# A change to a kernel

A Trainium2 kernel in raw Bass. Each change is traced through the code before it is run; then its result is given, and at the end why.

## The inputs

From the reference program:

~~~python
D_MODEL = 1024
BATCH = 1
SEQ = 256
DEPTH = 1
GLA_HEADS = 4
GLA_DK = 128
GLA_DV = 256
GLA_RANK = 16
GLA_TAU = 16.0
GLA_CHUNK = 64
GLA_QK = GLA_HEADS * GLA_DK
GLA_V = GLA_HEADS * GLA_DV
SGU_GROUPS = 8
SGU_CH = D_MODEL // SGU_GROUPS
SGU_W = SGU_GROUPS * SGU_CH
SGU_CHUNK = 128
PEER_HEADS = 8
PEER_NKEYS = 128
PEER_NEXP = PEER_NKEYS * PEER_NKEYS
PEER_DQ = 256
PEER_TOPK = 16
PEER_BLOCK = 128
EPS = 1e-6
IN_SIZES = (GLA_QK, GLA_QK, GLA_V, GLA_V, GLA_RANK, SGU_W, SGU_W, D_MODEL, D_MODEL)
IN_WIDTH = sum(IN_SIZES)
IN_SPLITS = [int(s) for s in np.cumsum(IN_SIZES)[:-1]]
DEPTH_2 = 2
GRID_W = 64
CTX_LEN = 256
ROPE_THETA = 10000.0
Q_BLOCK = 128
MLA_HEADS = 4
MLA_Q_RANK = 256
MLA_KV_RANK = 128
MLA_NOPE = 64
MLA_ROPE = 32
MLA_V = 64
DIFF_HEADS = 4
DIFF_QK = 32
DIFF_V = 2 * DIFF_QK
GQA_HEADS = 8
GQA_KV_HEADS = 2
GQA_DIM = 64
GQA_GROUP = GQA_HEADS // GQA_KV_HEADS
MIX_WIDTH = MLA_HEADS * MLA_V + DIFF_HEADS * DIFF_V + GQA_HEADS * GQA_DIM
def setup_inputs(seed=0):
    out = dict(first_inputs(seed))
    for name, value in second_inputs(seed + 1).items():
        if name != "x":
            out[name + "_2"] = value
    return out
def setup_inputs(seed=0):
    import zlib
    import numpy as np
    out = dict(_drawn_inputs(seed))
    spreads = {}
    factors = {'b_ada': 4.124,
     'norm1_w': 8.0,
     'w_alpha_up': 2.741,
     'b_alpha': 8.0,
     'gla_norm_w': 8.0,
     'sgu_ln_w': 8.0,
     'sgu_ln_b': 8.0,
     'sgu_b': 8.0,
     'norm2_w': 8.0,
     'peer_w_q': 8.0,
     'peer_keys1': 8.0,
     'peer_keys2': 8.0,
     'peer_down': 8.0,
     'peer_up': 8.0,
     'final_norm_w': 2.899,
     'g_attn_pre_2': 2.919,
     'g_mla_q_2': 8.0,
     'g_mla_kv_2': 6.572,
     'lambda_q2_2': 4.18,
     'lambda_k2_2': 7.059,
     'g_diff_sub_2': 24.616,
     'g_gqa_q_2': 8.0,
     'g_gqa_k_2': 8.0,
     'g_ffn_post_2': 2.893,
     'g_attn_post_2': 4.615,
     'lambda_q1_2': 8.0,
     'lambda_k1_2': 8.0}
    for name, (base, spread) in spreads.items():
        noise = np.random.default_rng([zlib.crc32(name.encode()), seed]).standard_normal(out[name].shape)
        drawn = base * np.exp(spread * noise) if base else spread * noise
        out[name] = __import__('jax').numpy.asarray(drawn.astype(out[name].dtype))
    for name, factor in factors.items():
        out[name] = (out[name] * factor).astype(out[name].dtype)
    return out
~~~

## The kernel

This version passes the check below. Parts that the changes do not touch are left out, as marked.

~~~python
import itertools
from contextlib import ExitStack
import numpy as np
import concourse.bass as bass
from concourse import mybir
ALU = mybir.AluOpType
ACT = mybir.ActivationFunctionType
AX = mybir.AxisListType
F32 = mybir.dt.float32
F32R = mybir.dt.float32r
U32 = mybir.dt.uint32
P = 128
# ... lines 13 to 20 left out
NF = 22
# ... lines 22 to 41 left out
        self.known, self.bank, self.counting = {}, {}, True
# ... lines 43 to 56 left out
    def at(self, *key):
        return self.known.get(key, ("start", 1)) if self.counting else self.known[key]
class Engine:
    def __init__(self, e, name, points):
        self.e, self.name, self.points = e, name, points
        self.stage, self.own, self.passed = "start", None, {}
    def wait_ge(self, *at):
        for p in at:
            if p is not None and self.passed.get(p[0], 0) < p[1]:
                self.passed[p[0]] = p[1]
                self.e.wait_ge(self.points.sem(p[0]), p[1])
# ... lines 68 to 70 left out
        self.own = (name, self.points.count[name])
        return sem, by
STAGE = {
    "sil": "mod", "sil2": "mod", "sil3": "mod", "mods": "mod", "A1": "mod", "A2": "mod",
    "norm_a": "norm", "norm_b": "norm", "nT": "norm",
# ... lines 76 to 82 stand in the diff
}
def chunk_keys(step):
    kind, a = step[0], step[1:]
    halves = lambda *k, n=1024: [k + ((c * n, (c + 1) * n),) for c in range(2)]
    if kind == "ada":
# ... lines 88 to 125 left out
def qkv_diff_first(l, s):
    t = (l, s, "a")
    first = [("nT", t, i, k) for i in range(2) for k in range(2)] + [("pj", l, s, 1), ("pj", l, s, 2), ("rd", l, s)]
# ... lines 129 to 145 left out
UNITS = make_units()
def head_of(n):
    return UNITS[n][1] + {1: 0, 0: 4, 2: 8}[UNITS[n][0]]
def attend_steps(l, s):
    out = []
    for n in range(48):
        now = ((n,) if n < 24 else (n, n + 1) if n % 2 == 0 else ()) if n < 40 else ()
        out += [("as", l, s, m) for m in now] + [("nm", l, s, n - 2)] * (2 <= n < 42)
        values = [("av", l, s, head_of(n - 6))] if 6 <= n < 46 and UNITS[n - 6][2:] == (1, 1) else []
# ... lines 155 to 167 left out
def ffn_steps(l, s):
    out = []
    for j in range(NF + LAG):
        out += [("fh", l, s, j, 0)] * (j < NF) + [("fz", l, s, j - 1)] * (1 <= j <= NF)
        out += [("fh", l, s, j, 1), ("fs", l, s, j)] * (j < NF) + [("fy", l, s, j - LAG)] * (j >= LAG)
# ... lines 173 to 179 stand in the diff
    ta, tb = sum(ca), sum(cb)
    out, i, j, da, db = [], 0, 0, 0.0, 0.0
# ... lines 182 to 191 left out
def make_plan():
    first, l0, l1 = ("ada",), ("ada2", 0), ("ada2", 1)
    fill = ada_steps(first, range(16, 48)) + [("A2",)]
    late = ada_steps(l0, range(16)) + [("mods", 0, "a")] + ada_steps(l0, range(16, 48))
    last = ada_steps(l1, range(48))
    plan = [("sil",)] + ada_steps(first, range(6)) + [("norm_a", "h1")] + ada_steps(first, range(6, 12))
    plan += [("norm_b", "h1")] + ada_steps(first, range(12, 16)) + [("A1",), ("mix_in",)]
    plan += [("nT", "h1", i, k) for i in range(2) for k in range(2)] + [("alr",)]
    plan += [("qk", j) for j in range(4)] + [("z",)]
    mix = []
    for j in range(4):
        mix += [("v", j), ("decay", j)]
    mix += [("sv", 0), ("decay", 4), ("sv", 1), ("decay", 5), ("sv", 2), ("sv", 3)]
    mix += [("ktT", i) for i in range(2)] + [("su", 0), ("ln", 0)] + [("AT", i) for i in range(2)]
# ... lines 206 to 213 stand in the diff
        if step[0] == "gb":
            plan.append(("merge", step[1]))
        if step[0] in among and step != ("gb", 3):
            n = among[step[0]][step[1]]
# ... lines 218 to 225 stand in the diff
    early = [("pe", j, q) for j in range(NA) for q in range(4)]
    def soon(k, parts=4):
        got, early[:] = early[:k * parts], early[k * parts:]
        return got
    plan += [("top_in",), ("norm_a", "h2"), ("norm_b", "h2")]
    plan += [("nT", "h2", i, k) for i in range(2) for k in range(2)]
# ... lines 232 to 249 left out
    peer = [("pm", SEQ[0])]
    def tile(kind, k, given):
        return [(kind, SEQ[k])] if given else []
    for k in range(P + LAG):
        kept = k < NA
        peer += tile("pl", k + 2, k + 2 < NA) + tile("pd", k, NA <= k < P)
        peer += tile("pm", k + 1, k + 1 < NA) + tile("ph", k - 1, NA < k <= P)
        peer += tile("pu", k - LAG, k >= LAG)
        peer += tile("ph", k, kept) + tile("pm", k, NA <= k < P)
        peer += [("sil2", 0)] * (k == 2) + [("sil3", 0)] * (k == 6)
        peer += take(k >= 10 and (k % 5 == 0 if k < NA else k > 102 or k % 2 == 0))
# ... lines 261 to 267 stand in the diff
    rows, rows1 = attend_steps(0, 0), attend_steps(0, 1)
    mla, mla1 = rows.index(("as", 0, 0, 16)), rows1.index(("as", 0, 1, 16))
    first, others, heads = qkv_diff_first(0, 0)
    gqa = rows.index(("as", 0, 0, 24))
    plan += weave(chain + first, weave(others1, rows1[:mla1]) + rows1[mla1:])
    plan += [("vt", 0)] + weave(others, rows[:mla]) + weave(heads, rows[mla:gqa]) + rows[gqa:-16] + [("gB", 0, 1, "a"), ("sil2", 1)] + rows[-16:]
    out0, out1, pre1 = out_steps(0, 0), out_steps(0, 1), pre_steps(0, 1)
    plan += out0[:1] + out1[:3] + [("sil3", 1)] + out1[3:] + out0[2:3] + pre1[:2] + out0[3:4] + pre1[2:]
    side = weave(ffn_steps(0, 1), last[:24])
    plan += weave(out0[1:2] + out0[4:] + pre_steps(0, 0), side[:-14]) + side[-14:] + [("mods", 1, "a")]
# ... lines 278 to 291 stand in the diff
for _step in PLAN:
    _keys = chunk_keys(_step)
    CHUNKS[_step] = list(range(len(ORDER), len(ORDER) + len(_keys)))
    ORDER += _keys
IS_SPLIT = [k[0] not in ("ada", "ada2") for k in ORDER]
# ... lines 297 to 301 left out
def program(nc, dram, out_d, xs_d, as_d, vec_d, T):
    with ExitStack() as st:
        T.begin(nc, st)
        def sb(name, words, dt=F32, where=st):
            return where.enter_context(nc.sbuf_tensor(name, [P, words], dt))
        def v2(ap, a):
# ... lines 308 to 316 stand in the diff
        R = sb("R", 28672, where=over)
        over.close()
        MH, ML = sb("MH", 2048, F32R), sb("ML", 2048, F32R)
        sb("behind", 28672 - 4096)
# ... lines 321 to 329 left out
        ident, iota = con["ident"], con["iota"]
# ... lines 331 to 384 left out
        qT, kT, vt = room(1024), room(1024), room(2048)
# ... lines 386 to 393 left out
        S = [room(1024) for _ in range(3)]
        o = room(2048)
        qd, ki, kt, xn = z, eA, la, big
# ... lines 397 to 399 left out
        gB1 = lnw
# ... lines 401 to 408 left out
        IF = room(512)
# ... lines 410 to 445 left out
        QS = {}
# ... lines 447 to 517 left out
        def row(l, s, n):
# ... lines 519 to 521 left out
        NORM = {
# ... lines 523 to 538 left out
        for step in PLAN:
# ... lines 540 to 556 left out
        def sync_program(e):
            sp = Engine(e, "sp", T)
            for n, key in enumerate(ORDER):
                if n >= NRAW:
                    if IS_SPLIT[n - NRAW]:
                        sp.wait_ge(T.at("hi", n - NRAW), T.at("lo", n - NRAW))
                    else:
                        sp.wait_ge(T.at("times", n - NRAW))
                e.dma_start(raw(n), source(key)).then_inc(*T.up(f"raw{n % NRAW}", 16, [("raw", n)]))
            out3 = out_d.rearrange("b (i p) d -> p (b i) d", p=P)
            for i in range(2):
                sp.wait_ge(T.at("x3" if i else "x3a", 1, 0, "f"))
# ... lines 569 to 571 left out
        def gpsimd_program(e):
# ... lines 573 to 581 left out
            def sil():
# ... lines 583 to 585 left out
                pool.wait_ge(T.at("cons"))
            def sil2(l):
                if l == 0:
                    pool.wait_ge(T.at("full", ("g", 63)), T.at("kept", NA - 3), T.at("hl", ("peer", NA - 2)),
                                 T.at("hl", ("peer", NA - 1)))
                else:
                    pool.wait_ge(T.at("out", ("dT", 0, 0)), T.at("vm", 0), T.at("vec", 0))
                load(f"crow2_{l}", crow2, dram["rows"][5760:7808].partition_broadcast(P))
            def norm(t):
                ss, r, _ = ss_of(t)
# ... lines 596 to 612 left out
            def ln(n):
# ... lines 614 to 617 left out
            def top_in():
                pool.wait_ge(T.at("x1", 3), T.at("full", ("wout", 3)))
                load("keys", keys, dram["keys"][:, :])
                e.dma_start(xs_d[:, :], X).then_inc(*T.up("d_xs", 16, [("saved",)]))
            def turn_rows(l):
                pool.wait_ge(T.at("out", ("vt", l)))
                n = turned_mod[l].shape[1]
                if l == "peer":
                    e.dma_start(vec_d[1, 160:168, :], vec_at[l][0:n, :]).then_inc(*T.up("d_peer", 16, [("vec", "peer")]))
# ... lines 627 to 630 left out
            def row_of(key, dst):
                l, a = VECS[key]
                pool.wait_ge(*[T.at("vec", "peer")] if key == "peer" else [T.at("vm", l), T.at("vec", l)])
# ... lines 634 to 636 left out
            def gB(l, s, k):
                pool.wait_ge(T.at("full", ("av", l, s, 5)) if k == "a" else T.at("scaled", ("op", l, s, 3)))
# ... lines 639 to 643 left out
            def c_in():
                pool.wait_ge(T.at("mul", ("peer", 99)), T.at("saved"))
# ... lines 646 to 650 left out
            def nT(t, i, k):
                if (i, k) == (1, 1) and t[2:] == ("a",):
                    l, s = t[:2]
                    q = QS[(l, s)]
                    pool.wait_ge(T.at("hT", t, 1), T.at("full", ("nT", t, 1, 1)))
# ... lines 656 to 664 left out
            def an_a(l, s, k):
# ... lines 666 to 676 left out
        def scalar_program(e):
# ... lines 678 to 684 left out
            def split_hi(n):
# ... lines 686 to 688 left out
                if k >= NSPL:
                    act.wait_ge(T.at("used", SPLITS[k - NSPL]))
# ... lines 691 to 695 left out
            def spread(key, dst):
                act.wait_ge(T.at("full", key))
                A(dst, ps(*key), ACT.Copy, ("out", key), key)
# ... lines 699 to 701 left out
            def sil_():
                e.dma_start(crow, dram["rows"][4736:5760].partition_broadcast(P)).then_inc(*T.up("d_crow", 16, [("crow_in",)]))
                e.dma_start(cols[:, :], dram["cols"][:, :]).then_inc(*T.up("d_cols", 16, [("cols",)]))
                e.dma_start(cons[:, :], dram["cons"][:, :]).then_inc(*T.up("d_cons", 16, [("cons",)]))
# ... lines 706 to 710 left out
            def norm_a(t):
# ... lines 712 to 714 left out
                act.wait_ge({"h1": T.at("x"), "fin": T.at("x2", 3), (0, 0, "a"): T.at("fin")}.get(t, T.at("xc")))
                junk = yb if n["ht"] is None else n["ht"][:, 0:1024]
                squares(n["x3"], ss_of(t)[0], junk, ("ss", t))
            def nT(t, i, k):
# ... lines 719 to 724 left out
                if k == 0:
                    key = ("nT", t, i, 0)
                    act.wait_ge(T.at("full", key), {"h1": T.at("A1"), "h2": T.at("A2")}.get(t) or T.at("mods", t[0], t[2]))
# ... lines 728 to 774 left out
            def ln(n):
# ... lines 776 to 789 left out
            def mT(i, k):
                turn_hi(("mT", i, k), MT, i, k)
            def wq(h):
                act.wait_ge(T.at("full", ("wq", h)))
                if h >= 2:
                    act.wait_ge(T.at("full", ("sc", h - 2)))
                A(qh[h % 2], ps("wq", h), ACT.Copy, ("out", ("wq", h)))
# ... lines 797 to 804 left out
            def selT(i):
# ... lines 806 to 809 left out
            def g(n):
# ... lines 811 to 815 left out
                src = ps(*key).rearrange("p (m e) -> p e m", m=4)
# ... lines 817 to 819 left out
            def hidden_hi(key):
                n = hidden[key]
                act.wait_ge(T.at("mul", key))
                if n >= 3:
                    act.wait_ge(T.at("second", hids[n - 3]))
# ... lines 825 to 841 left out
            def pl(j):
                act.wait_ge(T.at("kept", j), T.at("full", ("g", 63)))
                hidden_free(("peer", j))
                e.dma_start(hid_act(("peer", j)), as_d[j]).then_inc(*T.up(f"d_again{hidden[('peer', j)] % 4}", 16, [("gelu", j)]))
# ... lines 846 to 864 left out
            def pj(l, s, j):
# ... lines 866 to 872 left out
                elif j in (4, 5):
                    if (l, s) != (1, 1):
                        act.wait_ge(T.at("full", ("tr", l, s, "pd", 1)))
# ... lines 876 to 881 left out
                else:
                    if (l, s) == (1, 1):
                        act.wait_ge(T.at("kk", l, s))
                    A(q["PD3"][:, :, (j - 1) * 256:j * 256], p2, ACT.Copy, ("out", key))
            def scl(l, s, n):
                kc, src3 = low(l, s, n)[:2]
                act.wait_ge(T.at("out", ("pj", l, s, 7 if n == "k" else 0)))
                off = 56 if n == "k" else 62
                squares(src3, stat(off, 2, s), QS[(l, s)]["aT"][:, 0:kc * P], ("sq", l, s, n))
            def lr1(l, s, n):
                kc, _, gcol = low(l, s, n)[:3]
# ... lines 893 to 895 left out
                if n == "q":
                    act.wait_ge(T.at("full", ("lr2", l, s, "k", 1)))
                for k in range(kc):
                    A(aT3[:, k, :], ps(*key)[:, k * 256:(k + 1) * 256], ACT.Identity, ("out", key), scale=gcol[:, k:k + 1])
            def lr2(l, s, n, i):
                if n == "q":
                    key = ("lr2", l, s, n, i)
                    act.wait_ge(T.at("full", key), T.at("full", ("tr", l, s, "ka", 1)))
                    A(QS[(l, s)]["KA"][:, i * 384:(i + 1) * 384], ps(*key)[:, 0:384], ACT.Copy, ("out", key))
            def tr_(l, s, n, i):
                key = ("tr", l, s, n, i)
                _, rows, dst = turned(l, s, n, i)
# ... lines 908 to 910 left out
            def as_(l, s, n):
# ... lines 912 to 918 left out
            def at(l, s, n):
                key, W = ("at", l, s, n), 256 if s else 512
                g, i = head_of(n), UNITS[n][2]
                act.wait_ge(T.at("full", key))
                if g >= 2:
                    act.wait_ge(T.at("pv", l, s, g - 2))
                A(weights_t(l, s, g)[:, :, i * P:(i + 1) * P], v2(ps(*key)[:, 0:W], W // P), ACT.Copy, ("out", key))
            def ao(l, s, p):
# ... lines 927 to 929 left out
            def ad(l, s, p):
# ... lines 931 to 933 left out
            def dT(l, s):
# ... lines 935 to 943 stand in the diff
                      accum=stat(40 + 4 * i + j, 1))
                    act.wait_ge(act.own if j else None)
# ... lines 946 to 951 left out
            def an_b(l, s, k):
                for i in range(2):
                    act.wait_ge(T.at("x3" if i else "x3a", l, s, k))
# ... lines 955 to 960 left out
                A(hid_act(key), ps("fs", l, s, j)[:, 0:256], ACT.Silu, ("silu",) + key)
# ... lines 962 to 970 stand in the diff
                     "v": project("v", vt, ACT.Copy), "sv": project("sv", sv, ACT.Gelu), "su": project("su", su, ACT.Gelu),
# ... lines 972 to 978 stand in the diff
                upto = min(max([done] + [lead(n) for n in chunks]), len(ORDER))
# ... lines 980 to 989 left out
        def vector_program(e):
# ... lines 991 to 1010 left out
            def times_c(n):
                dve.stage = "ring"
                row, sums = modulation(n)
                dve.wait_ge(T.at(*row), T.at("raw", n))
                for k, (c, total) in enumerate(sums):
                    last = k == len(sums) - 1
# ... lines 1017 to 1019 left out
                    e.tensor_tensor_reduce(out=raw(n) if last else spare[n in in_ext], in0=raw(n), in1=c, scale=1.0, scalar=0.0,
                                           op0=ALU.mult, op1=ALU.add, accum_out=total).then_inc(*dve.up(("times" if last else "spare", n)))
# ... lines 1022 to 1042 left out
            def rope_a(*args):
                c, s, a4, b4, x1, x2 = turning(*args)
# ... lines 1045 to 1049 left out
            def rope_b(x4, cs, sn, n, half, tmp, *points):
                c, s, a4, b4, x1, x2 = turning(x4, cs, sn, n, half, tmp)
# ... lines 1052 to 1059 left out
            def top16(lists):
                first, dropped, second = [], [], []
# ... lines 1062 to 1101 left out
            def norm_a(t):
# ... lines 1103 to 1109 left out
            def norm_k(t):
# ... lines 1111 to 1113 left out
                for i in range(2):
                    if t in ROWNORM:
                        if i == 0:
                            dve.wait_ge(T.at("row", t + ("A",)), dve.own)
# ... lines 1118 to 1121 left out
            def norm_b(t):
                n, (a, r, y) = NORM[t], ss_of(t)
                newton(r, y, a, "norm", t)
                for i in range(2):
# ... lines 1126 to 1128 left out
                    elif t in ROWNORM:
                        dve.wait_ge(T.at("row", t + ("B",)))
# ... lines 1131 to 1134 left out
            def nT(t, i, k):
# ... lines 1136 to 1143 left out
                dve.wait_ge(T.at("full", key), {"h1": T.at("A1"), "h2": T.at("A2")}.get(t) or T.at("mods", t[0], t[2]))
# ... lines 1145 to 1155 left out
            def alr():
                dve.wait_ge(T.at("full", ("alr",)))
                cp(alrT[0:16, :], ps("alr")[0:16, 0:256], ("out", ("alr",)))
# ... lines 1159 to 1204 left out
            def ln(n):
# ... lines 1206 to 1216 left out
                    mean_eps(sq, D, "ln")
# ... lines 1218 to 1242 left out
            def sgu(i, j):
# ... lines 1244 to 1249 left out
            def gate_(kind, dst):
                def times(j):
# ... lines 1252 to 1254 left out
                    tt(d, d, v2(xn[:, (j % 2) * 512:(j % 2) * 512 + 512], 2), ALU.mult, ("gm", n))
                return times
            def merge(j):
                d, a = [v2(x, 2)[:, :, j * 256:(j + 1) * 256] for x in (o, su)]
                dve.wait_ge(dve.own)
# ... lines 1260 to 1268 stand in the diff
                tt(y, v2(ps(*key), 2), gB1[:, cs].unsqueeze(1).to_broadcast([P, 2, 256]), ALU.mult, ("out", key))
                dve.wait_ge(dve.own)
                tt(X3[:, :, cs], X3[:, :, cs], y, ALU.add, ("x1", j))
            def t16(h, half):
# ... lines 1273 to 1276 left out
            def if_():
                dve.wait_ge(dve.own)
                cp(IF, I16, ("IF",))
            def cand(i):
# ... lines 1281 to 1284 left out
            def top2(i, q):
# ... lines 1286 to 1321 left out
            def oh_(n):
                dve.wait_ge(T.at("selT", 0), T.at("selT", 1))
# ... lines 1324 to 1354 left out
                    ts(g, g, 1.0 - LAM_INIT[l], None, ALU.mult, None, ("lam",))
            def peer_out():
# ... lines 1357 to 1363 stand in the diff
            def scl(l, s, n):
# ... lines 1365 to 1373 left out
            def lr2(l, s, n, i):
# ... lines 1375 to 1380 left out
            def kpe(l, s):
                q = QS[(l, s)]
                dve.wait_ge(T.at("out", ("pj", l, s, 7)))
# ... lines 1384 to 1390 left out
            def gn_a(l, s):
                hd, nh, ss, r, y = heads(l, s)
                sq4 = (R[:, 16324:16580] if (l, s) == (1, 1) else DS[s][:, 0:2 * nh * 64]).rearrange("p (i n d) -> p i n d", i=2, n=nh)
                dve.wait_ge(T.at("out", ("pj", l, s, 6)), dve.own)
# ... lines 1395 to 1422 left out
            def qpe(l, s):
                if s == 0:
                    dve.wait_ge(T.at("out", ("lr2", l, s, "q", 1)))
                    rope(QS[(l, s)]["KA4"][:, :, :, 64:96], con["cosS"], con["sinS"], 4, 16, DS[s], ("qa", l, s))
            def rd(l, s):
                if s == 0:
                    dve.wait_ge(T.at("out", ("pj", l, s, 2)))
                    rope(QS[(l, s)]["PD3"].rearrange("p i (n d) -> p i n d", d=32), con["cosS"], con["sinS"], 16, 16,
                         DS[s], ("pd", l, s))
            def as_(l, s, n):
# ... lines 1433 to 1453 left out
            def ao(l, s, p):
# ... lines 1455 to 1458 left out
            def df_a(l, s):
                key, d, sq, sd = ("avd", l, s), QS[(l, s)]["Yd"], DS[s][:, 0:512], stat(136, 8, s)
                first = QS[(l, s)]["RS"][:, 0:16].rearrange("p (n u) -> p n u", u=2)[:, :, 0]
                by_tile = stat(144, 8, s).rearrange("p (h i) -> p i h", i=2).unsqueeze(3).to_broadcast([P, 2, 4, 64])
                e.reciprocal(stat(144, 8, s), first).then_inc(*dve.up())
# ... lines 1464 to 1479 left out
            def dT(l, s):
# ... lines 1481 to 1486 left out
            def scale(l, s, j):
                key, c = ("op", l, s, j), slice(j * 256, (j + 1) * 256)
                dve.wait_ge(T.at("squared", key), T.at("row", (l, s, "a")))
                tt(v2(QS[(l, s)]["oY"], 2)[:, :, c], v2(ps(*key), 2),
                   QS[(l, s)]["gB"][:, c].unsqueeze(1).to_broadcast([P, 2, 256]), ALU.mult, ("scaled", key), ("out", key))
            def an_a(l, s, k):
# ... lines 1493 to 1495 left out
                dve.wait_ge(dve.own)
# ... lines 1497 to 1502 stand in the diff
                for i in range(2):
                    stt(LX[s][:, i, :], v2(q["oY"], 2)[:, i, :], r[:, i:i + 1], LX[s][:, i, :], ALU.mult, ALU.add,
                        ("x3" if i else "x3a", l, s, k))
            def fs(l, s, j):
                key = (l, s, j)
                a = hid_act(key)
                dve.wait_ge(T.at("silu", *key))
# ... lines 1510 to 1524 stand in the diff
            done = 0
# ... lines 1526 to 1544 left out
        def tensor_program(e):
            pe = Engine(e, "pe", T)
            held, turn = {}, {}
            def take(key, rotation):
# ... lines 1549 to 1551 left out
                if b in held:
                    pe.wait_ge(*([T.at("squared", held[b]), T.at("scaled", held[b])] if held[b][0] == "fy" else
                                 [T.at("out", held[b])]))
                held[b], T.bank[key] = key, b
                return bk[b][:, :]
            def mm(out, lhsT, rhs, start, stop, *points):
# ... lines 1558 to 1563 stand in the diff
                    if n == len(srcs) - 1:
                        ins.then_inc(*pe.up(*points))
            def tok(key, b, Hs, n, chunks=None):
                for c, m in (chunks or dict(enumerate(CHUNKS[key]))).items():
# ... lines 1568 to 1570 left out
                    for i in range(2):
                        for k in range(4):
                            hs = [h[:, 4 * c + k, i * P:(i + 1) * P] for h in Hs]
                            for q, (x, y) in enumerate(pairs(hs, [v[:, k, :] for v in w])):
                                last = i == 1 and k == 3 and q == 2
# ... lines 1576 to 1578 left out
            def feat(m, out, Hs, *points, ks=range(8)):
                hi, lo = split(m)
                pe.wait_ge(T.at("hi", m), T.at("lo", m))
                w = (v2(hi, 8), v2(lo, 8))
                for k in ks:
# ... lines 1584 to 1597 stand in the diff
            PROJ = {(0, 1): (6, 7), (0, 0): (5, 7), (1, 0): (4, 7), (1, 1): (6, 7)}
            SCORE = {(0, 1): (0, 1, 2), (0, 0): (0, 1, 2, 3, 4), (1, 0): (0, 1, 2, 3, 5)}
# ... lines 1600 to 1606 stand in the diff
                    rotation = (0, 1, 2, 3)
                elif t == (0, 0, "a"):
# ... lines 1609 to 1617 stand in the diff
                        last = k == 7 and q == 2
                        mm(b[0:16, 0:256], x, y, k == 0 and q == 0, last, *((("full", ("alr",)),) if last else ()))
            def qk(j):
                b = take(("qk", j), MIX)
                for n, m in enumerate(CHUNKS[("qk", j)]):
                    feat(m, b[:, n * 256:(n + 1) * 256], H[0], *((("full", ("qk", j)),) if n == 1 else ()))
            def z_():
                pe.wait_ge(T.at("wau"), T.at("out", ("alr",)))
# ... lines 1626 to 1669 left out
            def sgu(i, j):
                key = ("sgu", i, j)
                b = take(key, MIX)
                pe.wait_ge(T.at("sgw0"), T.at("ln2"))
                for m in range(4):
                    g = 4 * j + m
# ... lines 1676 to 1692 stand in the diff
            def sc(h):
                key, q = ("sc", h), qh[h % 2]
                b = take(key, MIX)
                pe.wait_ge(T.at("out", ("wq", h)), T.at("keys"))
                for i in range(2):
                    for s in range(2):
                        mm(b[:, (i * 2 + s) * P:(i * 2 + s + 1) * P], q[:, s * 256 + i * P:s * 256 + (i + 1) * P],
                           keys[:, s * P:(s + 1) * P], True, True, *((("full", key),) if i == 1 and s == 1 else ()))
# ... lines 1701 to 1706 stand in the diff
                key = ("g", n // 2)
                b = ps(*key) if n % 2 else take(key, GATE)
                o1 = v2(TMP[:, (n % 3) * 512:(n % 3) * 512 + 256], 2)
                o2 = v2(TMP[:, (n % 3) * 512 + 256:(n % 3) * 512 + 512], 2)
                pe.wait_ge(T.at("one", n))
                for m in range(2):
# ... lines 1713 to 1719 stand in the diff
                    for h in range(2):
                        xs = [x[:, i * P:(i + 1) * P] for x in hid(key)]
# ... lines 1722 to 1729 stand in the diff
            def pd(j):
                b = take(("pd", j), (4, 5))
                feat(CHUNKS[("pd", j)][0], b[:, 0:256], H[0], ("full", ("pd", j)))
            def pu(j):
                if j == SEQ[0]:
# ... lines 1735 to 1741 stand in the diff
                    pe.wait_ge(T.at("A2"))
                    e.transpose(b[0:8, 0:P], turned_mod[l], ident).then_inc(*pe.up(("full", ("vt", l))))
                    return
                pe.wait_ge(T.at("mods", l, "f"))
                e.transpose(b[0:turned_mod[l].shape[1], 0:P], turned_mod[l], ident)
                e.transpose(b[0:turned_ab[l].shape[1], P:2 * P], turned_ab[l], ident).then_inc(*pe.up(("full", ("vt", l))))
# ... lines 1748 to 1753 stand in the diff
                kc, src3 = low(l, s, n)[:2]
                key, w = ("lr1", l, s, n), kc * P
                b = take(key, PROJ[(l, s)])
                pe.wait_ge(T.at("scl", l, s, n))
                for i in range(2):
                    src = QS[(l, s)]["aT"][:, 512 + i * w:512 + (i + 1) * w] if n == "k" else src3[:, i, :]
                    for k in range(kc):
                        ins = e.transpose(b[:, k * 256 + i * P:k * 256 + (i + 1) * P], src[:, k * P:(k + 1) * P], ident)
                        if i == 1 and k == kc - 1:
                            ins.then_inc(*pe.up(("full", key)))
            def lr2(l, s, n, i):
                kc, _, _, wb, w = low(l, s, n)
# ... lines 1766 to 1771 stand in the diff
                       *((("full", key),) if k == kc - 1 else ()))
            def tr_(l, s, n, i):
# ... lines 1774 to 1779 stand in the diff
                both = UNITS[n][0] == 2
                if both and n % 2:
                    return
                units = (n, n + 1) if both else (n,)
                banks = [take(("as", l, s, m), SCORE[(l, s)]) for m in units]
                if n in (0, 16, 24):
                    kt, qt = {0: ("pd", "pd"), 16: ("ka", "qa"), 24: ("kk", "pg")}[n]
                    pe.wait_ge(*[T.at("out", ("tr", l, k, kt, 1)) for k in (0, 1)[s:]], T.at("out", ("tr", l, s, qt, 1)))
                last = 0 if s else 1
                for k in range(last + 1):
                    for b, m in zip(banks, units):
                        qa, ks = score_in(l, s, m)
                        mm(b[:, k * 256:(k + 1) * 256], qa, ks[k], True, True, *((("full", ("as", l, s, m)),) if k == last else ()))
# ... lines 1793 to 1798 stand in the diff
                vals, pt, last = value_in(l, s, g), weights_t(l, s, g), 1 if s else 3
                if g in (0, 4, 8):
                    made = {0: ("pj", 3), 4: ("lr2", "k", 1), 8: ("pj", 6)}[g]
# ... lines 1802 to 1815 left out
            def dT(l, s):
                key, d = ("dT", l, s), QS[(l, s)]["Yd"]
                b = take(key, SCORE[(l, s)])
                pe.wait_ge(T.at("yd", l, s))
# ... lines 1820 to 1825 stand in the diff
                key = ("fs", l, s, j)
                b = take(key, (4, 5)) if n == 0 else ps(*key)
                pe.wait_ge(T.at("hT", (l, s, "f"), 1))
                feat(CHUNKS[("fh", l, s, j, n)][0], b[:, n * 256:(n + 1) * 256], H[s],
                     *((("full", key),) if n == 1 else ()))
            def fy(l, s, j):
                if j == 0:
# ... lines 1833 to 1839 stand in the diff
                     "av": av, "dq": dq, "dT": dT, "op": op, "fh": fh, "fy": fy}
            for kind in ("v", "sv", "su", "r", "ga", "gb"):
                steps[kind] = project(kind)
            for step in PLAN:
                pe.stage = STAGE.get(step[0], "layer")
                if step[0] in steps:
                    steps[step[0]](*step[1:])
def constants():
# ... lines 1848 to 1851 left out
    row, colm = (tok_ // 64).astype(np.float32), (tok_ % 64).astype(np.float32)
# ... lines 1853 to 1861 left out
def kernel(**inputs):
# ... lines 1863 to 1887 left out
    qa, kva, dq, dk, dv, gq, gk, gv = [w2[:, :, o2[n]:o2[n + 1]] for n in range(8)]
# ... lines 1889 to 1902 left out
        "wout": tiles(a["w_out"][0], 256),
        "wq": tiles(a["peer_w_q"][0], P),
# ... lines 1905 to 1927 left out
    points = Points()
    make(points)
    points.counting = False
# ... lines 1931 to 1933 left out
~~~

## The check

Each version is built for the chip and then run in the instruction-level simulator with its race detector on. The run must end, and the outputs must be finite and agree with the reference within bounds. A version can fail by a data race, a semaphore race, a deadlock, NaN or inf, wrong values, a read of memory that it has not written, or a refusal by the build. The simulator fills memory that was never written with NaN and refuses most reads of bytes that still belong to an earlier tile.

## Change 1, to the kernel above

~~~diff
--- before.py
+++ after.py
@@ -76,7 +76,7 @@
     "mix_in": "gla", "alr": "gla", "qk": "gla", "z": "gla", "decay": "gla", "ktT": "gla", "AT": "gla", "S": "gla",
     "o": "gla", "on": "gla",
     "v": "proj", "sv": "proj", "su": "proj", "r": "proj", "ga": "proj", "gb": "proj",
-    "ln": "sgu", "sgu": "sgu", "merge": "merge", "gB1": "merge", "mT": "merge", "wo": "merge",
+    "ln": "sgu", "sgu": "sgu", "merge": "merge", "gB1": "merge", "mT": "merge", "wo": "merge", "x1": "merge",
     "top_in": "topk", "wq": "topk", "sc": "topk", "IF": "topk", "t16": "topk", "cand": "topk", "top2": "topk",
     "pick": "topk", "selT": "topk",
     "oh": "gate", "g": "gate", "pe": "early", "pl": "peer", "pm": "peer", "ph": "peer", "pd": "peer", "pu": "peer", "peer_out": "peer",
@@ -173,7 +173,7 @@
     return out + [("fo", l, s), ("an_a", l, s, "f"), ("an_b", l, s, "f")]
 COST = {"nT": 0.5, "pj": 5.8, "lr1": 0.6, "lr2": 1.0, "tr": 0.6, "as": 1.0, "at": 0.5, "av": 1.5,
         "op": 5.8, "fh": 2.9, "fy": 2.8, "pd": 2.9, "pu": 2.8, "scl": 0.5, "rd": 1.0,
-        "norm_a": 3.0, "norm_b": 4.0, "norm_k": 3.0, "an_a": 3.0, "an_b": 4.0, "peer_out": 3.0, "ada": 1.5}
+        "norm_a": 3.0, "norm_b": 4.0, "norm_k": 3.0, "an_a": 3.0, "an_b": 4.0, "peer_out": 3.0, "ada": 1.5, "pause": 1.8}
 def weave(a, b):
     cost = lambda steps: [COST.get(s[0], 0.3) for s in steps]
     ca, cb = cost(a), cost(b)
@@ -206,8 +206,9 @@
     mix += [("S", 0, 0), ("S", 0, 1), ("su", 1), ("ln", 1), ("S", 1, 0), ("S", 1, 1), ("su", 2), ("ln", 2)]
     mix += [("S", 2, 0), ("S", 2, 1), ("su", 3), ("ln", 3)]
     mix += [("o", i, j) for i in range(2) for j in range(2)] + [("on",), ("r", 0)]
-    mix += [("sgu", i, j) for i in range(2) for j in range(2)]
-    mix += [("r", j) for j in range(1, 4)] + [("ga", j) for j in range(4)] + [("gb", j) for j in range(4)]
+    for i in range(2):
+        mix += [("sgu", i, j) for j in range(2)] + [("r", i + 1)]
+    mix += [("r", 3)] + [("ga", j) for j in range(4)] + [("gb", j) for j in range(4)]
     among = {"v": (1, 1, 0, 1), "sv": (1, 0, 2, 2), "r": (2, 2, 2, 2), "ga": (2, 2, 2, 2), "gb": (2, 2, 2, 2)}
     for step in mix:
         plan.append(step)
@@ -218,8 +219,8 @@
             plan, fill = plan + fill[:n], fill[n:]
         if step == ("gb", 2):
             plan += [("mT", i, 0) for i in range(2)]
-    plan += [("wo", 0, 0)] + [("mT", i, 1) for i in range(2)] + [("wo", 1, 0)] + fill + [("gB1", h) for h in range(2)]
-    plan += [("wo", 0, 1), ("wo", 1, 1), ("wo", 2, 0), ("wo", 2, 1), ("vt", "peer"), ("wo", 3, 0), ("wo", 3, 1)]
+    plan += [("wo", 0, 0)] + [("mT", i, 1) for i in range(2)] + [("wo", 1, 0)] + fill + [("wo", 0, 1)] + [("gB1", h) for h in range(2)]
+    plan += [("x1", 0), ("wo", 1, 1), ("x1", 1), ("wo", 2, 0), ("wo", 2, 1), ("x1", 2), ("vt", "peer"), ("wo", 3, 0), ("wo", 3, 1), ("x1", 3)]
     def take(k):
         got, late[:] = late[:k], late[k:]
         return got
@@ -261,7 +262,7 @@
     cut = peer.index(("pd", 102))
     ctx = [("c_in",), ("lam",), ("norm_a", (0, 1, "a")), ("norm_b", (0, 1, "a"))]
     first1, others1, _ = qkv_diff_first(0, 1)
-    ctx += first1
+    ctx += first1[:4] + [("pause",)] + first1[4:]
     peer += late + [("mods", 0, "f")]
     plan += peer[:cut] + weave(peer[cut:], ctx)
     chain = [("peer_out",), ("norm_a", "fin"), ("norm_b", "fin"), ("norm_a", (0, 0, "a")), ("norm_b", (0, 0, "a"))]
@@ -278,14 +279,22 @@
     kv1 = qkv_steps(1, 1, False)
     ffn = weave(ffn_steps(0, 0)[:-3], last[24:]) + [("mods", 1, "f")]
     plan += ffn[:60] + weave(ffn[60:], [("norm_k", (1, 1, "a")), ("norm_b", (1, 1, "a"))] + kv1[:4])
+    begun = ("fh", 0, 0, 0, 0)
+    plan.remove(begun)
+    plan.insert(plan.index(("fo", 0, 1)), begun)
     chain = [("fo", 0, 0), ("an_a", 0, 0, "f"), ("an_b", 0, 0, "f"), ("norm_k", (1, 0, "a")), ("norm_b", (1, 0, "a"))]
     first, others, heads = qkv_diff_first(1, 0)
-    plan += chain[:1] + kv1[4:5] + chain[1:2] + kv1[5:6] + chain[2:3] + kv1[6:8] + chain[3:] + kv1[8:-4] + first[:4]
+    values = ("pj", 1, 1, 3)
+    plan += chain[:1] + kv1[4:5] + chain[1:2] + kv1[5:7] + chain[2:3] + kv1[7:8] + [values] + chain[3:]
+    plan += [step for step in kv1[8:-4] if step != values] + first[:4]
     plan += kv1[-4:-2] + first[4:5] + kv1[-2:] + first[5:]
     rows = attend_steps(1, 0)
     mla, gqa = rows.index(("as", 1, 0, 16)), rows.index(("as", 1, 0, 24))
     plan += [("vt", 1)] + weave(others, rows[:mla]) + weave(heads, rows[mla:gqa]) + rows[gqa:]
     return plan + out_steps(1, 0) + pre_steps(1, 0) + ffn_steps(1, 0) + [("done",)]
+WARM = {("nT", "h1", 0, 0): 14, ("alr",): 16, ("nT", "h2", 0, 0): 11, ("wq", 0): 11, ("selT", 0): 5, ("selT", 1): 5,
+        ("at", 0, 1, 1): 6, ("at", 0, 1, 9): 4, ("tr", 0, 0, "kk", 0): 6, ("op", 0, 0, 1): 4, ("tr", 1, 0, "qa", 0): 3,
+        ("tr", 1, 0, "kk", 0): 9, ("nT", (1, 0, "f"), 0, 0): 23}
 SEQ = [NA - 2, NA - 1] + list(range(NA - 2)) + list(range(NA, P))
 PLAN = make_plan()
 ORDER, CHUNKS = [], {}
@@ -308,9 +317,9 @@
             return ap.rearrange("p (a b) -> p a b", a=a)
         RAW = sb("RAW", NRAW * 1024)
         SPL = sb("SPL", NSPL * 2048, F32R)
-        HH, HL = sb("HH", 2048, F32R), sb("HL", 2048, F32R)
         WHL = sb("WHL", 3 * 512, F32R)
         cols, cons = sb("cols", NCOL), sb("cons", NCON)
+        HH, HL = sb("HH", 2048, F32R), sb("HL", 2048, F32R)
         MOD, AB, ST = sb("MOD", 240), sb("AB", 176), sb("ST", 320)
         TMP, HID = sb("TMP", 2816), sb("HID", 256)
         over = ExitStack()
@@ -935,9 +944,7 @@
                 key = ("dT", l, s)
                 act.wait_ge(T.at("full", key))
                 A(H[s][0][:, 2:4, :], v2(ps(*key), 2), ACT.Copy, ("turned",) + key)
-            def wout(j, c):
-                if c == 0:
-                    return
+            def wout(j):
                 act.wait_ge(T.at("x1", j))
                 for i in range(2):
                     A(sv[:, 256 * (2 * (j % 2) + i):256 * (2 * (j % 2) + i) + 256], X3[:, i, j * 256:(j + 1) * 256], ACT.Square, ("x1s", j),
@@ -962,9 +969,9 @@
             def fz(l, s, j):
                 hidden_hi((l, s, j))
             def fo(l, s):
-                for c in (2, 3, 0, 1):
+                for c in range(4):
                     key = ("fy", l, s, c)
-                    act.wait_ge(T.at("full", ("fy", l, s)) if c >= 2 else T.at("scaled", key))
+                    act.wait_ge(T.at("full", key))
                     A(QS[(l, s)]["junk"][:, 512 * c:512 * c + 512], ps(*key), ACT.Square,
                       ("squared", key), ("an_s", l, s, "f"), accum=stat(40 + 4 * (c // 2) + c % 2, 1, s))
             steps = {"sil": sil_, "sil3": sil3, "norm_a": norm_a, "nT": nT, "mix_in": mix_in, "qk": qk, "decay": decay,
@@ -972,7 +979,7 @@
                      "r": gate_("r", ACT.Silu), "ga": gate_("ga", ACT.Sigmoid), "gb": gate_("gb", ACT.Sigmoid),
                      "ktT": ktT_, "AT": at_, "ln": ln, "o": o_, "gB1": gB1_, "mT": mT, "wq": wq, "sc": sc, "pick": pick,
                      "selT": selT, "g": g, "pe": pe_, "pl": pl, "ph": ph, "fz": fz, "pd": pd, "vt": turn_rows, "lam": lam, "pj": pj, "scl": scl, "lr1": lr1,
-                     "lr2": lr2, "tr": tr_, "as": as_, "at": at, "ao": ao, "ad": ad, "dT": dT, "op": op, "wo": wout,
+                     "lr2": lr2, "tr": tr_, "as": as_, "at": at, "ao": ao, "ad": ad, "dT": dT, "op": op, "x1": wout,
                      "an_b": an_b, "fs": fs, "fo": fo}
             done = 0
             def prepare(chunks, done):
@@ -1260,9 +1267,7 @@
                 tt(d, d, a, ALU.add, ("m", j))
             def mT(i, k):
                 turn_lo(("mT", i, k), MT, i, k)
-            def wout(j, c):
-                if c == 0:
-                    return
+            def wout(j):
                 key, cs = ("wout", j), slice(j * 256, (j + 1) * 256)
                 y = v2(v2(xn, 4)[:, j, :], 2)
                 dve.wait_ge(T.at("full", key), T.at("gB1", j // 2))
@@ -1357,7 +1362,7 @@
                 for c in range(4):
                     i, h = c // 2, c % 2
                     s, key = slice(h * 512, (h + 1) * 512), ("py", c)
-                    dve.wait_ge(T.at("full", ("py",)), T.at("row", "peer"), T.at("x3"), dve.own)
+                    dve.wait_ge(T.at("full", key), T.at("row", "peer"), T.at("x3"), dve.own)
                     tt(yb[:, s], ps(*key), gB2[:, s], ALU.mult, ("out", key))
                     dve.wait_ge(dve.own)
                     tt(LX[0][:, i, s], LX[0][:, i, s], yb[:, s], ALU.add, ("x2", c))
@@ -1497,6 +1502,8 @@
                 mean_eps(stat(8, 2, s), D, "an", l, s, k)
                 if k == "a":
                     scale(l, s, 3)
+                else:
+                    fo(l, s, True)
             def an_b(l, s, k):
                 q, a, r, y = QS[(l, s)], stat(8, 2, s), stat(10, 2, s), stat(12, 2, s)
                 newton(r, y, a, "an", l, s, k)
@@ -1510,15 +1517,15 @@
                 tt(a, a, ps("fs", *key)[:, 256:512], ALU.mult, ("mul", key), ("out", ("fs",) + key))
             def fz(l, s, j):
                 hidden_lo((l, s, j))
-            def fo(l, s):
-                for c in range(4):
+            def fo(l, s, last=False):
+                for c in (3,) if last else range(3):
                     key, h = ("fy", l, s, c), slice(512 * (c % 2), 512 * (c % 2) + 512)
-                    dve.wait_ge(T.at("full", ("fy", l, s)) if c < 2 else T.at("squared", key), T.at("row", (l, s, "f")))
+                    dve.wait_ge(T.at("squared", key), T.at("row", (l, s, "f")))
                     tt(v2(QS[(l, s)]["oY"], 2)[:, c // 2, h], ps(*key), QS[(l, s)]["gB"][:, h], ALU.mult, ("scaled", key))
             steps = {"A1": a1, "A2": a2, "mods": mods_, "norm_a": norm_a, "norm_k": norm_k,
                      "norm_b": norm_b, "nT": nT, "mix_in": mix_in, "alr": alr, "z": z_, "decay": decay, "S": S_, "ln": ln, "o": o_,
                      "on": on, "sgu": sgu, "r": gate_("r", o), "ga": gate_("ga", o), "gb": gate_("gb", su),
-                     "merge": merge, "mT": mT, "wo": wout, "t16": t16, "IF": if_, "cand": cand, "top2": top2,
+                     "merge": merge, "mT": mT, "x1": wout, "t16": t16, "IF": if_, "cand": cand, "top2": top2,
                      "pick": pick, "oh": oh_, "pm": pm, "ph": ph, "fz": fz, "lam": lam, "peer_out": peer_out, "scl": scl, "lr2": lr2,
                      "kpe": kpe, "gn_a": gn_a, "gn_b": gn_b, "gn_c": gn_c, "gn_d": gn_d, "qpe": qpe, "rd": rd, "as": as_, "nm": nm, "ao": ao, "df_a": df_a, "df_b": df_b, "dT": dT, "op": op,
                      "an_a": an_a, "an_b": an_b, "fs": fs, "fo": fo}
@@ -1558,6 +1565,9 @@
                 ins = e.matmul(out, lhsT, rhs, start=start, stop=stop, skip_group_check=True)
                 if points:
                     ins.then_inc(*pe.up(*points))
+            def warm(b, *step):
+                for _ in range(WARM.get(step, 0)):
+                    mm(b, ident, cons[:, 0:256], True, True)
             def blocks(b, srcs, rows, *points):
                 for n, a in enumerate(srcs):
                     ins = e.transpose(b[0:rows, n * P:(n + 1) * P], a, ident)
@@ -1584,14 +1594,18 @@
                     for q, (x, y) in enumerate(pairs([v[:, k, :] for v in w], [h[:, k, :] for h in Hs])):
                         last = k == 7 and q == 2
                         mm(out, x, y, k == 0 and q == 0, last, *((("used", m),) + points if last else ()))
-            def spread(key, gcol, rotation):
+            def spread(key, gcol, rotation, *points):
                 b = take(key, rotation)
+                warm(b[:, 0:256], *key)
+                pe.wait_ge(*points)
                 for k in range(4):
                     c = 4 * key[-1] + k
                     mm(b[:, k * P:(k + 1) * P], gcol[:, c:c + 1].to_broadcast([P, P]), ident, True, True,
                        *((("full", key),) if k == 3 else ()))
-            def columns(key, src, rotation):
+            def columns(key, src, rotation, *points):
                 b = take(key, rotation)
+                warm(b[:, 0:256], *key)
+                pe.wait_ge(*points)
                 k0 = 4 * key[-1]
                 blocks(b, [src[:, (k0 + k) * P:(k0 + k + 1) * P] for k in range(4)], P, ("full", key))
             MIX, GATE, EARLY = (0, 1, 2, 3, 4, 5), (2, 3, 4, 5), (6, 7)
@@ -1600,7 +1614,9 @@
             VALUE = {(0, 1): (3, 4), (0, 0): (6, 7), (1, 0): (6, 7)}
             REST = {(0, 1): (0, 1, 2), (0, 0): (6, 7), (1, 0): (5, 6, 7)}
             def nT(t, i, k):
-                pe.wait_ge(T.at("xn", t, i), T.at("cons"))
+                pe.wait_ge(T.at("cons"))
+                if t == "h1" and (i, k) == (0, 0):
+                    pe.wait_ge(T.at("times", 9))
                 if t in ("h1", "h2"):
                     rotation = MIX
                 elif t == (1, 0, "a"):
@@ -1609,9 +1625,10 @@
                     rotation = (5, 6, 7)
                 else:
                     rotation = (PROJ if t[2] == "a" else REST)[t[:2]]
-                columns(("nT", t, i, k), v2(NORM[t]["xn"], 2)[:, i, :], rotation)
+                columns(("nT", t, i, k), v2(NORM[t]["xn"], 2)[:, i, :], rotation, T.at("xn", t, i))
             def alr():
                 b = take(("alr",), MIX)
+                warm(b[:, 0:256], "alr")
                 pe.wait_ge(T.at("walr_lo"), T.at("hT", "h1", 1))
                 for k in range(8):
                     for q, (x, y) in enumerate(pairs([w[:, 16 * k:16 * k + 16] for w in walr2], [h[:, k, :] for h in H[0]])):
@@ -1676,17 +1693,16 @@
                     mm(b[:, m * P:(m + 1) * P], sgw[:, g * P:(g + 1) * P], sv3[:, i, g * P:(g + 1) * P], True, True,
                        *((("full", key),) if m == 3 else ()))
             def gB1_(h):
-                pe.wait_ge(T.at("A2"))
-                spread(("gB1", h), MOD[:, 16:24], MIX)
+                spread(("gB1", h), MOD[:, 16:24], MIX, T.at("A2"))
             def mT(i, k):
-                pe.wait_ge(T.at("m", 2 * k + 1))
-                columns(("mT", i, k), v2(o, 2)[:, i, :], MIX)
+                columns(("mT", i, k), v2(o, 2)[:, i, :], MIX, T.at("m", 2 * k + 1))
             def wout(j, c):
                 b = take(("wout", j), MIX) if c == 0 else ps("wout", j)
                 pe.wait_ge(T.at("out", ("mT", 1, c)))
                 tok(("wout", j), b, MT, 256, {c: CHUNKS[("wo", j, c)][0]})
             def wq(h):
                 b = take(("wq", h), MIX)
+                warm(b[:, 0:256], "wq", h)
                 pe.wait_ge(T.at("hT", "h2", 1))
                 for n, m in enumerate(CHUNKS[("wq", h)]):
                     feat(m, b[:, n * 256:(n + 1) * 256], H[0], *((("full", ("wq", h)),) if n == 1 else ()))
@@ -1701,6 +1717,7 @@
             def selT(i):
                 key, t = ("selT", i), TOP[i]
                 b = take(key, MIX)
+                warm(b[:, 0:256], *key)
                 pe.wait_ge(T.at("pick", i))
                 blocks(b, [t["gt"], t["side"][0]["res"], t["side"][1]["res"]], P, ("full", key))
             def g(n):
@@ -1713,7 +1730,7 @@
                     q = 2 * (n % 2) + m
                     done = [("ohs", n)] + [("full", key)] * (n % 2)
                     mm(b[:, q * P:(q + 1) * P], o1[:, m, :], o2[:, m, :], True, True, *(done if m == 1 else ()))
-            def second_product(key, m, banks, first, last, *points):
+            def second_product(key, m, banks, first, last, whole):
                 hi, lo = split(m)
                 pe.wait_ge(T.at("hh", key), T.at("hl", key), T.at("hi", m), T.at("lo", m))
                 for i in range(2):
@@ -1722,8 +1739,9 @@
                         ys = [y[:, h * 512:(h + 1) * 512] for y in (hi, lo)]
                         for q, (x, y) in enumerate(pairs(xs, ys)):
                             end = i == 1 and h == 1 and q == 2
-                            mm(banks[2 * i + h], x, y, first and q == 0, last and q == 2,
-                               *((("used", m), ("second", key)) + points if end else ()))
+                            points = [("full", whole + (2 * i + h,))] * (last and q == 2)
+                            points += [("used", m), ("second", key)] * end
+                            mm(banks[2 * i + h], x, y, first and q == 0, last and q == 2, *points)
             def pe_(j, q):
                 b = take(("pe", j), EARLY) if q == 0 else ps("pe", j)
                 feat(CHUNKS[("pe", j, 0)][0], b[:, 0:256], H[0], ("full", ("pe", j)), ks=range(2 * q, 2 * q + 2))
@@ -1735,7 +1753,7 @@
                     for c in range(4):
                         take(("py", c), (c,))
                 second_product(("peer", j), CHUNKS[("pu", j)][0], [ps("py", c) for c in range(4)], j == SEQ[0], j == P - 1,
-                               *((("full", ("py",)),) if j == P - 1 else ()))
+                               ("py",))
             def turn_rows(l):
                 b = take(("vt", l), MIX if l == "peer" else PROJ[(l, 0)])
                 if l == "peer":
@@ -1748,6 +1766,7 @@
             def pj(l, s, j):
                 key = ("pj", l, s, j)
                 b = take(key, PROJ[(l, s)])
+                warm(b[:, 0:256], *key)
                 pe.wait_ge(T.at("hT", (l, s, "a"), 1))
                 tok(key, b, H[s], 160 if j == 7 else 256)
             def lr1(l, s, n):
@@ -1766,6 +1785,7 @@
                 key = ("lr2", l, s, n, i)
                 aT3 = v2(QS[(l, s)]["aT"][:, 0:kc * 256], kc)
                 b = take(key, PROJ[(l, s)])
+                warm(b[:, 0:256], *key)
                 pe.wait_ge(T.at("out", ("lr1", l, s, n)), T.at(("wkvb" if n == "k" else "wqb") + f"{l}{s}"))
                 for k in range(kc):
                     mm(b[:, 0:w], aT3[:, k, i * P:(i + 1) * P], v2(wb, kc)[:, k, :], k == 0, k == kc - 1,
@@ -1774,6 +1794,7 @@
                 key = ("tr", l, s, n, i)
                 srcs, rows, _ = turned(l, s, n, i)
                 b = take(key, PROJ[(l, s)][:1] if s == 0 and n in ("kk", "pg") else PROJ[(l, s)])
+                warm(b[:, 0:256], *key)
                 pe.wait_ge(turned_after(l, s, n))
                 blocks(b, srcs, rows, ("full", key))
             def as_(l, s, n):
@@ -1793,6 +1814,7 @@
             def at(l, s, n):
                 key = ("at", l, s, n)
                 b = take(key, SCORE[(l, s)])
+                warm(b[:, 0:256], *key)
                 pe.wait_ge(T.at("nm", l, s, n))
                 blocks(b, [row(l, s, n)[:, k * P:(k + 1) * P] for k in range(2 if s else 4)], P, ("full", key))
             def av(l, s, g):
@@ -1820,6 +1842,7 @@
                 blocks(b, [d[:, i, k * P:(k + 1) * P] for k in range(2) for i in range(2)], P, ("full", key))
             def op(l, s, j):
                 b = take(("op", l, s, j), REST[(l, s)])
+                warm(b[:, 0:256], "op", l, s, j)
                 pe.wait_ge(T.at("out", ("dT", l, s)), T.at("out", ("av", l, s, 5)))
                 tok(("op", l, s, j), b, H[s], 256)
             def fh(l, s, j, n):
@@ -1833,7 +1856,7 @@
                     for c in range(4):
                         take(("fy", l, s, c), (c,))
                 second_product((l, s, j), CHUNKS[("fy", l, s, j)][0], [ps("fy", l, s, c) for c in range(4)], j == 0,
-                               j == NF - 1, *((("full", ("fy", l, s)),) if j == NF - 1 else ()))
+                               j == NF - 1, ("fy", l, s))
             steps = {"nT": nT, "alr": alr, "qk": qk, "z": z_, "ktT": ktT_, "AT": at_, "S": S_,
                      "o": o_, "sgu": sgu, "gB1": gB1_, "mT": mT, "wo": wout, "wq": wq, "sc": sc, "selT": selT, "g": g,
                      "pe": pe_, "pd": pd, "pu": pu, "vt": turn_rows, "pj": pj, "lr1": lr1, "lr2": lr2, "tr": tr_, "as": as_, "at": at,
~~~

### Trace

**Step 1. Hunks in order.**
- STAGE gains `"x1": "merge"`. COST gains `"pause"`.
- `mix`: `r` 1 and 2 move between the `sgu` pairs.
- `gB1` moves behind `("wo", 0, 1)`, and evacuation becomes the step `("x1", j)`.
- `ctx` gains a pause. `begun` moves ahead of `("fo", 0, 1)`. `kv1` is cut at other points, and `("pj",1,1,3)` comes earlier. The WARM table is new.
- HH/HL are allocated after cols and cons.
- Scalar and vector `wout` lose `c`. Scalar `fo` runs c = 0..3. Vector `peer_out` waits per bank, and vector `fo` defers c = 3 to `an_a`.
- Tensor: `warm`, points for `spread`/`columns`, a `("times", 9)` wait, and per-bank `full` points in `second_product`.

**Step 2. The x1 step.** The new tail is wo00, mT01, mT11, wo10, fill, wo01, gB1 0, gB1 1, x1 0, wo11, x1 1, wo20, wo21, x1 2, vt, wo30, wo31, x1 3. Does a bank come round too early? Number the MIX banks from wout 0.
- wout 0 = b0, mT01 = b1, mT11 = b2, wout 1 = b3, gB1 0 = b4, gB1 1 = b5.
- wout 2 takes b0 and waits for `("out", ("wout", 0))`, which vector x1 0 gives earlier in the plan.
- vt takes b1 and wout 3 takes b2, both released by mT.

No bank is taken before its release.

**Step 3. Can these engines block each other?** Vector x1 0 waits `T.at("full", key), T.at("gB1", j // 2)`. The first comes from PE at wo01, the second from Scalar at gB1, which itself needs PE's gB1 spread. That spread needs A2, the last entry of `fill`. Every producer stands earlier in the plan on its own queue. Scalar x1 waits `T.at("x1", j)`, issued at the same plan position by Vector. PE still runs both halves of `wo`, because only Scalar and Vector were renamed. The body of `chunk_keys` that handles unknown kinds is left out; gB1 and mT already pass through it.

**Step 4. The r/sgu order.** Scalar has no `sgu` entry in its table, so its own sequence r0, r1, r2, r3 is unchanged. Vector multiplies `o` by 512-word slices of `xn` in `gate_`, in the same r order. `on` still precedes r0. The `sgu` bodies on Vector are mostly left out. PE take order changes, but `take` waits on whatever key holds the bank.

**Step 5. `begun`.** `plan.remove(begun)` finds the only ("fh",0,0,0,0). Is H[0] ready at the new place? `pre_steps(0, 0)` is woven with `side[:-14]`, and `fo` of (0,1) lies in the last 14, since in `ffn_steps` only `an_a` and `an_b` follow it. PE also waits `T.at("hT", (l, s, "f"), 1)`. Bank: the rotation (4,5) has seen all 22 `fs` takes of (0,1), and the next take waits for the old `fs` out. Between this half and ("fh",0,0,0,1) stand `fo`, `an_a`, `an_b`, ada and mods, none of which takes 4 or 5. The second half uses `ps(*key)`, the same bank. ORDER is rebuilt from PLAN, so the weight chunk moves along with the step.

**Step 6. `kv1`.** New order: fo00, kv1[4], an_a, kv1[5], kv1[6], an_b, kv1[7], pj 3, norm_k, norm_b, then the rest without pj 3. kv1[6] now precedes an_b. If its destination overlaid the (0,0) oY or LX data that an_b reads, that would matter, but `qkv_steps` and the QS table are left out. pj 3 still follows an_b, where Scalar waits `T.at("x3" if i else "x3a", l, s, k)`. The printed `kk` wait belongs to the branch with `(j - 1) * 256`, which writes PD3. Nothing printed makes pj 3 wait for a later step.

**Step 7. Warm matmuls.** `mm(b, ident, cons[:, 0:256], True, True)` is an fp32 product of K = 128, M = 128, N = 256: 1 KiB per partition, half a bank.
- Who writes cons? The `d_cons` DMA does, and PE waits `T.at("cons")` in the first `nT`, ahead of `columns`.
- Who could be reading b? Each `warm` follows `take`, which waits for the former holder's evacuation.
- Can dummy data leak into a sum? By the Trainium skill's PSUM page, a first matmul clears the written-bits of its bank and quadrants and overwrites. For `alr` the real first product has start at k = 0, q = 0 on partitions 0–15, quadrant 0, and only those rows are copied out. `wq` and `pj` begin their groups with start.
- Transposes also overwrite. `selT` writes 384 columns, a superset of the dummy's 256. A `tr` with fewer rows has only its own rows to evacuate.

Matmuls complete in program order on PE, so the dummies land first.

**Step 8. Moved waits.** `xn`, A2 and m are now awaited inside `columns`/`spread` after `take`, but still before the first real read. `blocks` and the spread matmuls come after `pe.wait_ge(*points)`. The extra `T.at("times", 9)` names the point that `times_c` raises. Sixteen ada steps precede this nT, so with at least one chunk each chunk 9 is theirs, and Vector needs nothing from this nT to reach it.

**Step 9. Per-bank `full`.** For j = 127 (or 21), i=0 h=0 q=2 gives `whole + (0,)`, and i=1 h=1 gives index 3 together with used and second. The names become ("py", c) and ("fy", l, s, c), matching `T.at("full", key)` in `peer_out` and Scalar `fo`. Vector reads bank 0 while PE writes bank 1. The skill's PSUM page says different banks do not collide.

**Step 10. `fo`.** Scalar squares bank c, then Vector waits `T.at("squared", key)` and reads the same bank, so their reads are ordered for all four c. Previously the two engines crossed. c = 3 is scaled in `an_a` after `mean_eps`; `an_b` runs `newton` and then reads oY. Is that same-engine read after write covered? The "a" path already ends `an_a` with `scale(l, s, 3)` writing oY, but that alone does not close it. Newton's body is left out; it likely has own-waits for its writes of `y` and `r`, and those come after the scaled op. `take` for a bank held by fy waits squared and scaled, and an_a(0,1,f) precedes fy(0,0,0).

**Step 11. Earlier writes.** junk and oY for c = 0 are now written while PE still multiplies banks 1–3, reading hid(key) and the split weights. The old `fo` waited for the whole product. H[s] is finished by then, because every fh of (l, s) precedes the last fy. Whether junk or oY overlaps a hidden slot depends on the QS table, which is left out; HID and TMP are separate tensors from R. No overlap shows.

**Step 12. HH/HL.** The sizes are unchanged and only the order differs. All uses printed go through names.

**Step 13. Weighing.** No printed line yields a certain fault. The riskiest new access is the early junk/oY write beside the last product, then kv1[6] ahead of `an_b`; for the PSUM side, the per-bank `full` point closes it. A data race through an unseen overlay would be the likeliest failure. The forecast is that the version passes.

Verdict before the run: it passes the check (chance of passing: 77 in 100).

### Result

The version passed the check. It also gave the right result on a Trainium2 chip.

## Why change 1 passed

A near version failed with a data race:

~~~text
PsumBankConflict: PSUM bank conflict (core 0): DVE READ(bk0) and the earlier Activation READ(bk0) both use PSUM bank 0, partitions 0-31, and nothing orders them: the earlier instruction is Activation instruction #1450 and engine DVE is only synchronized with Activation instructions through #1449.
Prior Instruction I-5473 : ACT Activation out=[dt.float32@R_set+11140:[[28672, 128], [1, 512]], dt.float32@ST_set+200:[[320, 128], [1, 1]]] in=[dt.float32@bk0_set:[[512, 128], [1, 512]], 0, 1, 0] func=ActivationFunctionType.Square  update:S[act_layer]++1
[cut]
~~~

From that version to this one:

~~~diff
--- before.py
+++ after.py
@@ -1503,4 +1503,6 @@
                 if k == "a":
                     scale(l, s, 3)
+                else:
+                    fo(l, s, True)
             def an_b(l, s, k):
                 q, a, r, y = QS[(l, s)], stat(8, 2, s), stat(10, 2, s), stat(12, 2, s)
@@ -1516,8 +1518,8 @@
             def fz(l, s, j):
                 hidden_lo((l, s, j))
-            def fo(l, s):
-                for c in range(4):
+            def fo(l, s, last=False):
+                for c in (3,) if last else range(3):
                     key, h = ("fy", l, s, c), slice(512 * (c % 2), 512 * (c % 2) + 512)
-                    dve.wait_ge(T.at("full", key), T.at("row", (l, s, "f")))
+                    dve.wait_ge(T.at("squared", key), T.at("row", (l, s, "f")))
                     tt(v2(QS[(l, s)]["oY"], 2)[:, c // 2, h], ps(*key), QS[(l, s)]["gB"][:, h], ALU.mult, ("scaled", key))
             steps = {"A1": a1, "A2": a2, "mods": mods_, "norm_a": norm_a, "norm_k": norm_k,
~~~

The easiest break is `fo`, where Scalar and Vector now both read each of the four `fy` banks in the same order, c = 0, 1, 2, 3. `full` is raised by PE per bank and orders a reader only after the product. It does not order the two readers.

Scalar's `act.wait_ge(T.at("full", key))` precedes its Square of bank c, and that Square raises `("squared", key)`. Vector's `dve.wait_ge(T.at("squared", key), T.at("row", (l, s, "f")))` then holds its multiply of that bank back. The call `fo(l, s, True)` in `an_a` passes the same wait for c = 3, which `range(3)` leaves out.

The near version had `T.at("full", key)` on Vector. Its message names Activation I-5473, a Square of `bk0_set` with 512 columns that updates `act_layer`, and a DVE read of bank 0, synchronized with Activation only through #1449 while the Square is #1450. The two versions differ only in Vector's `fo` and the call to it in `an_a`, and `take(("fy", l, s, c), (c,))` puts c in bank c, so the pair is c = 0 of `fo`.

The rule is in the message and the PSUM page: two engines may not touch one bank and quadrant unordered, reads against reads included. The passing kernel before the change was protected by crossing the waits: Scalar waited `scaled` for c < 2, Vector waited `squared` for c >= 2.

The trace in hindsight. The forecast was right. Step 10 decided it: it puts Vector behind `squared` for all four c, and the near version's conflict confirms that wait is needed.

Step 13 is false in "for the PSUM side, the per-bank `full` point closes it". The near version's Vector waited on exactly that point and still conflicted; `squared` closes it.

Step 1 is false in "`r` 1 and 2 move between the `sgu` pairs". The loop gives `sgu` 0, `r` 1, `sgu` 1, `r` 2, so only `r` 1 moves between the pairs and `r` 2 still follows both. The forecast does not rest on it.

The other numbers recount: banks b0 to b5 then b0, 384 columns for `selT`, 1 KiB of warm output, sixteen ada steps, 22 `fs` takes.

Steps 4, 6, 10 (Newton's body) and 11 rested on left-out lines, and step 5's "lies in the last 14" is a guess. The pass settles for the simulator the doubts over `kv1[6]` ahead of `an_b` and the early junk/oY writes; the chip run gave right results too.

To carry over. When a change gives each PSUM bank its own completion point so that two engines can start reading sooner, check that one reader waits on the other reader's point and not only on the product's, since two reads of one bank and quadrant already conflict.
